# Restrict the DeltaNet output normalisation to the live columns of each chunk

A Trainium2 kernel in raw Bass, reviewed for correctness before it was run.

## The reference

~~~python
import jax, jax.numpy as jnp
from jax import lax
import numpy as np
D_MODEL = 2048
BATCH = 1
SEQ = 512
DEPTH = 1
DEC_BATCH = 1
DEC_SEQ = 32
PAST_LEN = 512
CHUNK = 64
D_MIX = D_MODEL
POOL_WIDTH = D_MIX // 2
POOL_WINDOWS = (2, 4, 8, 16)
POOL_GROUP = POOL_WIDTH // len(POOL_WINDOWS)
POOL_HIST = max(POOL_WINDOWS) - 1
DN_WIDTH = D_MIX - POOL_WIDTH
DN_HEAD_DIM = 128
DN_HEADS = DN_WIDTH // DN_HEAD_DIM
CONV_WIDTH = 4
CONV_HIST = CONV_WIDTH - 1
IN_PROJ = POOL_WIDTH + 3 * DN_WIDTH + 2 * DN_HEADS + DN_WIDTH
N_MEM = 256
MEM_HEADS = 4
MEM_HEAD_DIM = D_MODEL // MEM_HEADS
PEER_HEADS = 8
N_KEYS = 128
N_EXPERTS = N_KEYS * N_KEYS
PEER_QUERY = 256
PEER_HALF = PEER_QUERY // 2
PEER_TOPK = 16
PEER_BLOCK = 128
EPS = 1e-6
kernel_name = "streaming_pool_deltanet_peer_step"
def _rmsnorm(x, g):
    xf = x.astype(jnp.float32)
    y = xf * lax.rsqrt(jnp.mean(xf * xf, axis=-1, keepdims=True) + EPS)
    return (y * g.astype(jnp.float32)).astype(x.dtype)
def _l2norm(x):
    xf = x.astype(jnp.float32)
    return xf * lax.rsqrt(jnp.sum(xf * xf, axis=-1, keepdims=True) + EPS)
def _pool_mixer(u, hist, w_pool, pool_scale, start):
    L = u.shape[1]
    u_ext = jnp.concatenate([hist.astype(u.dtype), u], axis=1)
    cs = jnp.pad(jnp.cumsum(u_ext.astype(jnp.float32), axis=1), ((0, 0), (1, 0), (0, 0)))
    end = cs[:, POOL_HIST + 1:POOL_HIST + 1 + L]
    pos = start + jnp.arange(L, dtype=jnp.int32)
    outs = []
    for gi, w in enumerate(POOL_WINDOWS):
        sl = slice(gi * POOL_GROUP, (gi + 1) * POOL_GROUP)
        wsum = end[..., sl] - cs[:, POOL_HIST + 1 - w:POOL_HIST + 1 - w + L, sl]
        count = jnp.minimum(pos + 1, w).astype(jnp.float32)
        mix = wsum / count[None, :, None] - u[..., sl].astype(jnp.float32)
        outs.append(jnp.einsum('blc,cd->bld', mix.astype(u.dtype), w_pool[gi]))
    out = jnp.concatenate(outs, axis=-1) * pool_scale
    return out, u_ext[:, -POOL_HIST:]
def _short_conv(hist, xin, w):
    L = xin.shape[1]
    ext = jnp.concatenate([hist.astype(xin.dtype), xin], axis=1)
    out = ext[:, 0:L] * w[0]
    for i in range(1, CONV_WIDTH):
        out = out + ext[:, i:i + L] * w[i]
    return jax.nn.silu(out), ext[:, -CONV_HIST:]
def _gated_delta_chunked(q, k, v, g, beta, S0):
    B, L, H, d = q.shape
    n = L // CHUNK
    def to_chunks(t):
        t = t.reshape((B, n, CHUNK, H) + t.shape[3:])
        return jnp.moveaxis(t, 3, 1)
    q, k, v, g, beta = (to_chunks(t) for t in (q, k, v, g, beta))
    gam = jnp.cumsum(g, axis=-1)
    tril = jnp.tril(jnp.ones((CHUNK, CHUNK), bool))
    strict = jnp.tril(jnp.ones((CHUNK, CHUNK), bool), -1)
    decay = jnp.exp(jnp.where(tril, gam[..., :, None] - gam[..., None, :], -jnp.inf))
    kb = k * beta[..., None]
    A = jnp.where(strict, jnp.einsum('bhntd,bhnsd->bhnts', kb, k) * decay, 0.0)
    lhs = A + jnp.eye(CHUNK, dtype=A.dtype)
    rhs = jnp.concatenate([v * beta[..., None], kb * jnp.exp(gam)[..., None]], axis=-1)
    sol = lax.linalg.triangular_solve(lhs, rhs, left_side=True, lower=True)
    u_val, w_k = sol[..., :d], sol[..., d:]
    att = jnp.einsum('bhntd,bhnsd->bhnts', q, k) * decay
    q_dec = q * jnp.exp(gam)[..., None]
    k_dec = k * jnp.exp(gam[..., -1:] - gam)[..., None]
    g_last = jnp.exp(gam[..., -1])
    xs = tuple(jnp.moveaxis(t, 2, 0) for t in (u_val, w_k, att, q_dec, k_dec, g_last))
    def step(S, inp):
        uc, wc, ac, qc, kc, gc = inp
        v_new = uc - jnp.einsum('bhtk,bhkv->bhtv', wc, S)
        o = jnp.einsum('bhtk,bhkv->bhtv', qc, S) + jnp.einsum('bhts,bhsv->bhtv', ac, v_new)
        S = S * gc[..., None, None] + jnp.einsum('bhtk,bhtv->bhkv', kc, v_new)
        return S, o
    S, o = lax.scan(step, S0, xs)
    o = jnp.moveaxis(o, 0, 2).reshape(B, H, L, d)
    return jnp.moveaxis(o, 1, 2), S
def _deltanet_mixer(qkv, a, b, z, conv_hist, S0, conv_w, a_log, dt_bias, norm_dn):
    B, L, _ = qkv.shape
    c, new_conv = _short_conv(conv_hist, qkv, conv_w)
    q, k, v = jnp.split(c, 3, axis=-1)
    shp = (B, L, DN_HEADS, DN_HEAD_DIM)
    q = _l2norm(q.reshape(shp)) * (DN_HEAD_DIM ** -0.5)
    k = _l2norm(k.reshape(shp))
    v = v.reshape(shp).astype(jnp.float32)
    beta = jax.nn.sigmoid(b.astype(jnp.float32))
    g = -jnp.exp(a_log.astype(jnp.float32)) * jax.nn.softplus(a.astype(jnp.float32) + dt_bias.astype(jnp.float32))
    pad = (-L) % CHUNK
    if pad:
        p4 = ((0, 0), (0, pad), (0, 0), (0, 0))
        p3 = ((0, 0), (0, pad), (0, 0))
        q, k, v = jnp.pad(q, p4), jnp.pad(k, p4), jnp.pad(v, p4)
        g, beta = jnp.pad(g, p3), jnp.pad(beta, p3)
    o, S = _gated_delta_chunked(q, k, v, g, beta, S0.astype(jnp.float32))
    o = o[:, :L]
    o = _rmsnorm(o, norm_dn) * jax.nn.silu(z.reshape(shp).astype(jnp.float32))
    return o.reshape(B, L, DN_WIDTH).astype(qkv.dtype), new_conv, S.astype(S0.dtype)
def _mem_kv(mem, norm_mem, w_mk, w_mv):
    B, M, _ = mem.shape
    m = _rmsnorm(mem, norm_mem)
    k = jnp.einsum('bmd,de->bme', m, w_mk).reshape(B, M, MEM_HEADS, MEM_HEAD_DIM)
    v = jnp.einsum('bmd,de->bme', m, w_mv).reshape(B, M, MEM_HEADS, MEM_HEAD_DIM)
    return k, v
def _mem_attend(h, mk, mv, w_mq, w_mo):
    B, L, _ = h.shape
    q = jnp.einsum('bld,de->ble', h, w_mq).reshape(B, L, MEM_HEADS, MEM_HEAD_DIM)
    s = jnp.einsum('blhd,bmhd->bhlm', q, mk).astype(jnp.float32) * (MEM_HEAD_DIM ** -0.5)
    p = jax.nn.softmax(s, axis=-1).astype(mv.dtype)
    o = jnp.einsum('bhlm,bmhd->blhd', p, mv).reshape(B, L, D_MODEL)
    return jnp.einsum('bld,de->ble', o, w_mo)
def _peer(h, w_pq, sub_keys, u_experts, v_experts):
    B, L, D = h.shape
    t = h.reshape(-1, D)
    T = t.shape[0]
    pad = (-T) % PEER_BLOCK
    t = jnp.pad(t, ((0, pad), (0, 0))).reshape(-1, PEER_BLOCK, D)
    def block(xb):
        qh = jnp.einsum('td,de->te', xb, w_pq).reshape(PEER_BLOCK, PEER_HEADS, 2, PEER_HALF)
        s = jnp.einsum('thcd,hckd->thck', qh, sub_keys).astype(jnp.float32)
        sv, si = lax.top_k(s, PEER_TOPK)
        cand = (sv[:, :, 0, :, None] + sv[:, :, 1, None, :]).reshape(PEER_BLOCK, PEER_HEADS, -1)
        cid = (si[:, :, 0, :, None] * N_KEYS + si[:, :, 1, None, :]).reshape(PEER_BLOCK, PEER_HEADS, -1)
        top_s, top_pos = lax.top_k(cand, PEER_TOPK)
        eid = jnp.take_along_axis(cid, top_pos, axis=-1)
        gate = jax.nn.softmax(top_s, axis=-1)
        ue = u_experts[eid]
        act = jax.nn.gelu(jnp.einsum('thkd,td->thk', ue, xb).astype(jnp.float32), approximate=False)
        coef = (gate * act).astype(xb.dtype)
        ve = v_experts[eid]
        return jnp.einsum('thk,thkd->td', coef, ve)
    out = lax.map(block, t).reshape(-1, D)[:T]
    return out.reshape(B, L, D)
def _layer(x, pool_hist, conv_hist, S0, mem_k, mem_v, start, lw):
    (norm_mix, w_in, w_pool, pool_scale, conv_w, a_log, dt_bias, norm_dn, w_out,
     norm_xattn, w_mq, w_mo, norm_ffn, w_pq, sub_keys, u_experts, v_experts) = lw
    h = _rmsnorm(x, norm_mix)
    proj = jnp.einsum('bld,de->ble', h, w_in)
    off = POOL_WIDTH + 3 * DN_WIDTH
    u_pool = proj[..., :POOL_WIDTH]
    qkv = proj[..., POOL_WIDTH:off]
    a = proj[..., off:off + DN_HEADS]
    b = proj[..., off + DN_HEADS:off + 2 * DN_HEADS]
    z = proj[..., off + 2 * DN_HEADS:]
    pool_out, new_pool = _pool_mixer(u_pool, pool_hist, w_pool, pool_scale, start)
    dn_out, new_conv, new_S = _deltanet_mixer(qkv, a, b, z, conv_hist, S0, conv_w, a_log, dt_bias, norm_dn)
    x = x + jnp.einsum('ble,ed->bld', jnp.concatenate([pool_out, dn_out], axis=-1), w_out)
    x = x + _mem_attend(_rmsnorm(x, norm_xattn), mem_k, mem_v, w_mq, w_mo)
    x = x + _peer(_rmsnorm(x, norm_ffn), w_pq, sub_keys, u_experts, v_experts)
    return x, new_pool, new_conv, new_S
def setup_inputs(seed: int = 0) -> dict:
    key = jax.random.key(seed)
    ks = jax.random.split(key, 32)
    f32 = jnp.float32
    def nrm(k, shape, scale):
        return jax.random.normal(k, shape, f32) * scale
    def gain(k, shape):
        return 1.0 + 0.02 * jax.random.normal(k, shape, f32)
    dt = jnp.exp(jax.random.uniform(ks[20], (DEPTH, DN_HEADS), f32, np.log(1e-3), np.log(1e-1)))
    return {
        "x_prompt": nrm(ks[0], (BATCH, SEQ, D_MODEL), 1.0),
        "mem_prompt": nrm(ks[1], (BATCH, N_MEM, D_MODEL), 1.0),
        "x_sample": nrm(ks[2], (DEC_BATCH, DEC_SEQ, D_MODEL), 1.0),
        "cache_pool": nrm(ks[3], (DEPTH, DEC_BATCH, POOL_HIST, POOL_WIDTH), 1.0),
        "cache_conv": nrm(ks[4], (DEPTH, DEC_BATCH, CONV_HIST, 3 * DN_WIDTH), 1.0),
        "state_dn": nrm(ks[5], (DEPTH, DEC_BATCH, DN_HEADS, DN_HEAD_DIM, DN_HEAD_DIM), 0.1),
        "cache_mem_k": nrm(ks[6], (DEPTH, DEC_BATCH, N_MEM, MEM_HEADS, MEM_HEAD_DIM), 1.0),
        "cache_mem_v": nrm(ks[7], (DEPTH, DEC_BATCH, N_MEM, MEM_HEADS, MEM_HEAD_DIM), 1.0),
        "norm_mix": gain(ks[8], (DEPTH, D_MODEL)),
        "w_in": nrm(ks[9], (DEPTH, D_MODEL, IN_PROJ), D_MODEL ** -0.5),
        "w_pool": nrm(ks[10], (DEPTH, len(POOL_WINDOWS), POOL_GROUP, POOL_GROUP), POOL_GROUP ** -0.5),
        "pool_scale": gain(ks[11], (DEPTH, POOL_WIDTH)),
        "conv_w": nrm(ks[12], (DEPTH, CONV_WIDTH, 3 * DN_WIDTH), CONV_WIDTH ** -0.5),
        "a_log": jnp.log(jax.random.uniform(ks[13], (DEPTH, DN_HEADS), f32, 1.0, 16.0)),
        "dt_bias": dt + jnp.log(-jnp.expm1(-dt)),
        "norm_dn": gain(ks[14], (DEPTH, DN_HEAD_DIM)),
        "w_out": nrm(ks[15], (DEPTH, D_MIX, D_MODEL), D_MIX ** -0.5),
        "norm_xattn": gain(ks[16], (DEPTH, D_MODEL)),
        "norm_mem": gain(ks[17], (DEPTH, D_MODEL)),
        "w_mq": nrm(ks[18], (DEPTH, D_MODEL, D_MODEL), D_MODEL ** -0.5),
        "w_mk": nrm(ks[19], (DEPTH, D_MODEL, D_MODEL), D_MODEL ** -0.5),
        "w_mv": nrm(ks[21], (DEPTH, D_MODEL, D_MODEL), D_MODEL ** -0.5),
        "w_mo": nrm(ks[22], (DEPTH, D_MODEL, D_MODEL), D_MODEL ** -0.5),
        "norm_ffn": gain(ks[23], (DEPTH, D_MODEL)),
        "w_pq": nrm(ks[24], (DEPTH, D_MODEL, PEER_HEADS * PEER_QUERY), D_MODEL ** -0.5),
        "sub_keys": nrm(ks[25], (DEPTH, PEER_HEADS, 2, N_KEYS, PEER_HALF), PEER_HALF ** -0.5),
        "u_experts": nrm(ks[26], (DEPTH, N_EXPERTS, D_MODEL), D_MODEL ** -0.5),
        "v_experts": nrm(ks[27], (DEPTH, N_EXPERTS, D_MODEL), PEER_HEADS ** -0.5),
        "norm_final": gain(ks[28], (D_MODEL,)),
    }
def reference(x_prompt, mem_prompt, x_sample, cache_pool, cache_conv, state_dn, cache_mem_k, cache_mem_v,
              norm_mix, w_in, w_pool, pool_scale, conv_w, a_log, dt_bias, norm_dn, w_out,
              norm_xattn, norm_mem, w_mq, w_mk, w_mv, w_mo,
              norm_ffn, w_pq, sub_keys, u_experts, v_experts, norm_final):
    xp, xs = x_prompt, x_sample
    Bp = x_prompt.shape[0]
    pool_p, conv_p, dn_p, mk_p, mv_p = [], [], [], [], []
    pool_s, conv_s, dn_s = [], [], []
    for l in range(DEPTH):
        lw = (norm_mix[l], w_in[l], w_pool[l], pool_scale[l], conv_w[l], a_log[l], dt_bias[l], norm_dn[l],
              w_out[l], norm_xattn[l], w_mq[l], w_mo[l], norm_ffn[l], w_pq[l], sub_keys[l],
              u_experts[l], v_experts[l])
        mk, mv = _mem_kv(mem_prompt, norm_mem[l], w_mk[l], w_mv[l])
        zp = jnp.zeros((Bp, POOL_HIST, POOL_WIDTH), xp.dtype)
        zc = jnp.zeros((Bp, CONV_HIST, 3 * DN_WIDTH), xp.dtype)
        zs = jnp.zeros((Bp, DN_HEADS, DN_HEAD_DIM, DN_HEAD_DIM), xp.dtype)
        xp, np_, nc_, ns_ = _layer(xp, zp, zc, zs, mk, mv, 0, lw)
        pool_p.append(np_); conv_p.append(nc_); dn_p.append(ns_); mk_p.append(mk); mv_p.append(mv)
        xs, np2, nc2, ns2 = _layer(xs, cache_pool[l], cache_conv[l], state_dn[l],
                                   cache_mem_k[l], cache_mem_v[l], PAST_LEN, lw)
        pool_s.append(np2); conv_s.append(nc2); dn_s.append(ns2)
    y_prompt = _rmsnorm(xp, norm_final)
    y_sample = _rmsnorm(xs, norm_final)
    return (y_prompt, y_sample,
            jnp.stack(pool_p), jnp.stack(conv_p), jnp.stack(dn_p), jnp.stack(mk_p), jnp.stack(mv_p),
            jnp.stack(pool_s), jnp.stack(conv_s), jnp.stack(dn_s))
_drawn_inputs = setup_inputs
def setup_inputs(seed=0):
    import zlib
    import numpy as np
    out = dict(_drawn_inputs(seed))
    spreads = {}
    factors = {'pool_scale': 3.142,
     'norm_dn': 3.977,
     'norm_xattn': 8.0,
     'norm_mem': 2.838,
     'norm_final': 7.468,
     'norm_ffn': 6.23}
    for name, (base, spread) in spreads.items():
        noise = np.random.default_rng([zlib.crc32(name.encode()), seed]).standard_normal(out[name].shape)
        drawn = base * np.exp(spread * noise) if base else spread * noise
        out[name] = __import__('jax').numpy.asarray(drawn.astype(out[name].dtype))
    for name, factor in factors.items():
        out[name] = (out[name] * factor).astype(out[name].dtype)
    return out
~~~

## The kernel before

This version passed the check below.

Parts that the change does not touch are left out, as marked.

~~~python
from contextlib import ExitStack
import numpy as np
import concourse.bass as bass
from concourse import mybir
F32 = mybir.dt.float32
F32R = mybir.dt.float32r
U32 = mybir.dt.uint32
ALU = mybir.AluOpType
ACT = mybir.ActivationFunctionType
AX_X = mybir.AxisListType.X
P = 128
D = 2048
KT = D // P
TP, TS = 512, 32
T = TP + TS
HALF = T // 2
NCH = 5
TPAD = NCH * P
M = 256
EPS = 1e-6
HEADS = 8
LEVELS = 7
MH, MHT = 4, 4
MEM_SCALE = float(MHT * P) ** -0.5
TOPK = 16
GRP = 4
NGRP = P // GRP
LOWEST = -3.0e38
PRIME = 1
# ... lines 30 to 41 left out
UNITS = V0 + P
Z_AT, AB_AT, POOL_AT, QKV_AT = (u - Z0 for u in (Z0, AB0, POOL0, QKV0))
MK_AT = OUT0 - Z0
AHEAD = 8
BEHIND = 4
FILL_AT = MK_AT + AHEAD
FILL = 6
TC = 32
V_MIX, V_XATTN, V_MEM, V_FFN, V_FINAL = (16 * i for i in range(5))
V_POOL = 80
V_CONV = V_POOL + 8
V_DN = V_CONV + 96
V_EPS = V_DN + 1
V_ALOG = V_EPS + 1
V_DT = V_ALOG + 8
NV = V_DT + 8
C_ID = 0
C_ONE = C_ID + P
C_CUM = C_ONE + P
C_LEV = C_CUM + P
C_IOTA = C_LEV + LEVELS * P
C_CNT = C_IOTA + P
C_VALID = C_CNT + 64
NC = C_VALID + NCH * HEADS
# ... lines 66 to 92 left out
def build(nc, a):
    es = ExitStack()
    def sem(name):
        return es.enter_context(nc.semaphore(name))
# ... lines 97 to 110 left out
    XR = start
    HR = XR + 4 * KT * T
    RR = HR + 8 * KT * T
    CR = RR + 6 * 4 * KT * P
    WR = -(-(CR + 4 * (NC + NV + 4 * NCH * HEADS) + 256) // 64) * 64
    W_SIZE = nc.sbuf_usable_end - WR
    NR_SIZE = 8 * 4 * T
    NR = (nc.sbuf_usable_end - NR_SIZE) // 64 * 64
    H_SIZE = 8 * KT * T
# ... lines 120 to 141 left out
    pu = es.enter_context(nc.psum_tensor("pu", [P, 2, 2, 512], F32))
    pm = es.enter_context(nc.psum_tensor("pm", [P, 2, 2, 512], F32))
    SLOT = [t[:, s].rearrange("p b n -> p (b n)") for t in (pu, pm) for s in (0, 1)]
# ... lines 145 to 147 left out
    qkv_s = nc.dram_tensor("qkv_s", (24, P, TPAD), F32, kind="Internal").ap()
    q_s = nc.dram_tensor("q_s", (KT, P, TPAD), F32, kind="Internal").ap()
    z_s = nc.dram_tensor("z_s", (P, 8, T), F32, kind="Internal").ap()
    pooled_s = nc.dram_tensor("pooled_s", (P, 8, T), F32, kind="Internal").ap()
    x_s = nc.dram_tensor("x_s", (P, KT, T), F32, kind="Internal").ap()
    h_s = nc.dram_tensor("h_s", (P, P, T), F32, kind="Internal").ap()
    gate_s = nc.dram_tensor("gate_s", (NGRP, P, T * GRP), F32, kind="Internal").ap()
# ... lines 155 to 172 left out
    def split_lo(eng, u, slot, how=None):
        eng.wait_ge(hi_ready, u + 1)
        (how or nc.vector).tensor_tensor(wlo[:, slot], raw[:, slot], whi[:, slot].bitcast(F32), ALU.subtract).then_inc(lo_ready, 1)
    def products(outs, terms, first=True, last=True, before=None, after=None, step=None):
        for n, (wh, wl, xs) in enumerate(terms):
            if before:
# ... lines 179 to 219 left out
    def act_square(act, src, k, s, n, base):
        act.wait_ge(squares_summed, (k - s) + (base + PRIME))
        nc.scalar.activation(squares[:, s, 0:n], row(src, k), ACT.Square).then_inc(squared, 1)
    def sum_squares(eng, k, s, n, base, how=None):
        eng.wait_ge(squared, k + (base + 1))
# ... lines 225 to 235 left out
    with nc.Block() as block:
        @block.sync
        def _(sp):
            sp.dma_start(vecs[:], a["vecs"]).then_inc(vecs_loaded, 16)
            for j in range(4):
                if j % 2 == 0:
# ... lines 242 to 251 left out
    class Norm:
# ... lines 253 to 258 left out
        def act(self, act):
# ... lines 260 to 263 left out
            act.wait_ge(scale_logged, 5)
            nc.scalar.activation(rinv[:, 0:self.n], rinv[:, 0:self.n], ACT.Exp, scale=-0.5).then_inc(scale_ready, 1)
        def dve(self, dve):
            dve.wait_ge(scale_ready, 5)
# ... lines 268 to 280 left out
    CL = 3 + TP + 3 + TS
# ... lines 282 to 286 left out
    PH = 15
    PL = PH + TP + PH + TS
# ... lines 289 to 300 left out
    NG = NCH * HEADS
# ... lines 302 to 307 left out
    with nc.Block() as block:
# ... lines 309 to 316 left out
        def _(pe):
# ... lines 318 to 323 left out
            pe.wait_ge(set_loaded, 16)
            unit_product(pe, Z_AT, 0, before=lambda k: pe.wait_ge(next_lo, k + 1))
            unit_product(pe, Z_AT + 1, 1, before=total)
            with pe.Fori(1, 4) as i:
# ... lines 328 to 331 left out
        def _(act):
# ... lines 333 to 341 left out
            for j in range(4):
                act.wait_ge(x_loaded[j], 16)
                for k in range(4 * j, 4 * j + 4):
                    nc.scalar.activation(xhi[:, k], x[:, k], ACT.Copy, scale=gain(k)).then_inc(next_hi, 1)
                for k in range(4 * j, 4 * j + 4):
                    act_square(act, x, k, k % 2, T, 0)
# ... lines 348 to 353 left out
            act.wait_ge(scale_logged, 1)
            nc.scalar.activation(scale, scale, ACT.Exp, scale=-0.5).then_inc(scale_ready, 1)
            ahead(0, 1)
            gated(0, 0)
# ... lines 358 to 363 left out
        def _(dve):
# ... lines 365 to 367 left out
            def scaled_z(i, s):
                u, slot, _ = unit(Z_AT, i, s)
                finished(dve, u + 1)
                nc.vector.tensor_tensor(in_two(z_in[s]), both(slot), in_two(scale), ALU.mult).then_inc(psum_free, 1)
            split_lo(dve, 0, 0)
            dve.wait_ge(squares_summed, PRIME)
# ... lines 374 to 424 left out
    def act_decays(act):
        act.wait_ge(g_chain, 4)
        nc.scalar.activation(gt[2][:], gt[1][:], ACT.Exp).then_inc(g_act, 1)
        act.wait_ge(g_act, 1)
        nc.scalar.activation(gt[3][:], gt[2][:], ACT.Ln, bias=1.0).then_inc(g_act, 1)
        nc.scalar.activation(gt[5][:, 0:HEADS], vecs[:, V_ALOG:V_ALOG + HEADS], ACT.Exp)
        nc.scalar.activation(beta[:].rearrange("p (c h) -> p c h", c=NCH), ab[:, :, 8:16], ACT.Sigmoid).then_inc(g_act, 1)
    with nc.Block() as block:
# ... lines 433 to 450 left out
        def _(pe):
            unit_product(pe, AB_AT, AB_AT % 2)
            for g in range(5):
                if g < 4:
                    for s in (0, 1):
# ... lines 456 to 462 left out
                        elif (g, s) == (0, 1):
                            pe.wait_ge(decay_ready, 1)
                            nc.tensor.matmul(pm[:, 1, 0, 0:NG], cum, gcol[:], start=True, stop=True).then_inc(decay_summed, 1)
                g -= 1
                if g < 0:
# ... lines 468 to 481 left out
        def _(act):
            split_hi(act, POOL_AT % 2, POOL_AT // 2 + 1, AB_AT)
            for g in range(5):
# ... lines 485 to 495 left out
                for d in (0, 1) if g >= 0 else ():
                    act.wait_ge(mixed, 2 * g + d + 1)
                    scale = vecs[:, V_POOL + 2 * g + d:V_POOL + 2 * g + d + 1]
                    nc.scalar.activation(in_two(cat[:, 2 * g + d]), pm[:, d, :, 0:HALF], ACT.Copy, scale=scale).then_inc(mixed_out, 1)
        @block.vector
        def _(dve):
# ... lines 502 to 510 left out
            for g in range(4):
                for s in (0, 1):
# ... lines 513 to 520 left out
                    nc.vector.tensor_copy(e[:, S0 - PH:S0], phist[:, j])
                    nc.vector.tensor_tensor(e[:, S0:PL], out[:, 1, TP - HALF:HALF], scale[:, TP:T], ALU.mult).then_inc(psum_free, 1)
                    taken(dve, POOL_AT + j)
                    cur = e
# ... lines 525 to 550 left out
    def act_qkv(act, u, slot, i, s):
# ... lines 552 to 554 left out
        nc.scalar.activation(convd[:, s, 0:TP], acc[3][:, 0:TP], ACT.Silu)
        nc.scalar.activation(convd[:, s, TP:T], acc[3][:, TP + 3:TP + 3 + TS], ACT.Silu).then_inc(silu_done, 1)
    def pool_qkv(pool, u, slot, i, s):
        j = 2 * i + s
# ... lines 559 to 593 left out
    MEM_TILES = {18: range(0, 4), 19: range(4, 7), 20: range(7, 10), 21: range(10, 13), 22: range(13, 16), 23: ()}
    k_stored = [primed["k_stored0"], primed["k_stored1"]]
    HALF_WAY = KT // 2
    LAST = 11
    with nc.Block() as block:
# ... lines 599 to 623 left out
        def _(pe):
            def total(k):
                if k == KT // 2:
                    pe.wait_ge(mem_summed, KT + 2)
                    nc.tensor.matmul(pm[:, 0, 0, 0:M], ones, mem_sum[:], start=True, stop=True).then_inc(total_ready, 1)
            with pe.Fori(0, HALF_WAY) as i:
                for s in (0, 1):
# ... lines 631 to 646 left out
        def _(act):
# ... lines 648 to 653 left out
            with act.Fori(0, HALF_WAY) as i:
                for s in (0, 1):
                    project(i, s)
                    act.wait_ge(mem_summed, 2 * i + (s + 1))
                    nc.scalar.activation(mem_squares[:, s], row(mem, 2 * i + s), ACT.Square).then_inc(mem_squared, 1)
            for s in (0, 1):
                project(HALF_WAY, s)
            act.wait_ge(total_ready, 2)
            nc.scalar.activation(mem_scale[:], pm[:, 0, 0, 0:M], ACT.Ln, scale=1.0 / D, bias=vecs[:, V_EPS:V_EPS + 1]).then_inc(scale_logged, 1)
            act.wait_ge(scale_logged, 2)
            nc.scalar.activation(mem_scale[:], mem_scale[:], ACT.Exp, scale=-0.5).then_inc(scale_ready, 1)
            act.wait_ge(cat_parked, 32)
            for i in range(HALF_WAY + 1, LAST + 1):
                for s in (0, 1):
                    project(i, s)
                    for k in MEM_TILES[2 * i + s]:
                        act.wait_ge(mem_scaled, k + 1)
                        nc.scalar.copy(memhi[:, k], mem[:, k]).then_inc(mem_hi, 1)
            for n in range(BEHIND):
                u, s = MK_AT + n, n % 2
                split_hi(act, (u + 1) % 2, (u + 1) // 2 + 1, u)
                finished(act, u + 1)
                act.wait_ge(k_stored[s], 16 * (n // 2) + PRIME)
                nc.scalar.copy(k_out[:, s], pu[:, u % 2, 0, 0:M]).then_inc(psum_free, 1)
        @block.vector
        def _(dve):
            def project(i, s):
# ... lines 681 to 683 left out
                dve_qkv(dve, u, slot, i, s)
            nc.vector.tensor_copy(scale_kept[:], scale).then_inc(scale_copied, 1)
            nc.vector.memset(mem_sum[:], 0.0).then_inc(mem_summed, 2)
            dve.wait_ge(scale_copied, 1)
# ... lines 688 to 696 left out
            for i in range(HALF_WAY + 1, LAST + 1):
                for s in (0, 1):
                    for k in MEM_TILES[2 * i + s]:
                        nc.vector.scalar_tensor_tensor(mem[:, k], mem[:, k], vecs[:, V_MEM + k:V_MEM + k + 1], mem_scale[:], ALU.mult, ALU.mult).then_inc(mem_scaled, 1)
                    project(i, s)
                    for k in MEM_TILES[2 * i + s]:
# ... lines 703 to 713 left out
    S_sample = deltanet(nc, es, sem, region, a, dict(
        s_stored=s_stored,
        HR=HR, H_SIZE=H_SIZE, WR=WR, W_SIZE=W_SIZE, consts=consts, vecs=vecs, gcol=gcol, beta=beta, gcum=gcum, egcum=egcum, cat=cat,
        SLOT=SLOT, qkv_s=qkv_s, ident=ident, ones=ones, cum=cum, primed=primed,
# ... lines 718 to 720 left out
    class Split:
        cat_hi = sem("cat_hi")
        cat_lo = [sem("cat_lo0"), sem("cat_lo1")]
        def sp(self, sp):
            sp.dma_start(a["dn_sample"].rearrange("h p n -> p h n"), S_sample[:]).then_inc(s_stored, 16)
            for j in range(4):
                for s in (0, 1):
# ... lines 728 to 735 left out
        def act(self, act):
            with act.Fori(0, KT) as k:
                nc.scalar.copy(row(xhi, k), row(cat, k)).then_inc(self.cat_hi, 1)
        def lower(self, eng, how, s):
            with eng.Fori(0, KT // 2) as i:
# ... lines 741 to 755 left out
    def residual_and_projection(run, base, gain, split=None, first_head=None, renormalise=False):
# ... lines 757 to 760 left out
        LAST = KT // 2 - 1
# ... lines 762 to 764 left out
        with nc.Block() as block:
# ... lines 766 to 792 left out
            def _(act):
# ... lines 794 to 800 left out
                def upper(k):
                    nc.scalar.activation(xhi[:, k], x[:, k], ACT.Copy, scale=column(k)).then_inc(next_hi, 1)
                if split:
                    split.act(act)
# ... lines 805 to 824 left out
                act.wait_ge(scale_logged, run + 3)
                nc.scalar.activation(rinv[:], rinv[:], ACT.Exp, scale=-0.5).then_inc(scale_ready, 1)
                project(0, 1)
                with act.Fori(1, LAST) as i:
# ... lines 829 to 832 left out
                if renormalise:
                    for k in range(KT):
# ... lines 835 to 838 left out
                        else:
                            finished(act, base2 + KT)
                        nc.scalar.copy(xhi[:, k], normal(k)).then_inc(renormed_hi, 1)
            @block.vector
            def _(dve):
# ... lines 844 to 879 left out
                def rescale(out, k):
                    nc.vector.scalar_tensor_tensor(out, row(x, k), vecs[:, bass.ds(k + gain, 1)], rinv[:], ALU.mult, ALU.mult).then_inc(rescaled, 1)
                with dve.Fori(1, LAST) as i:
                    for s in (0, 1):
# ... lines 884 to 938 left out
    STRETCH = 8
    ROUTED = NCH * STRETCH
    TCH = T // TC
    CHUNK_UNITS = 4
    TABLED = ROUTED + CHUNK_UNITS * TCH
# ... lines 944 to 1082 left out
    ROUTE_LINKS = 23
    QUADS = TC // 4
# ... lines 1085 to 1127 left out
    with nc.Block() as block:
# ... lines 1129 to 1184 left out
        def _(act):
            with act.Fori(0, NCH) as t:
                for m in range(STRETCH):
                    hidden_act(act, 0, STRETCH, t, m)
                    if m == STRETCH - 2:
                        act.wait_ge(less_max, t + 1)
                        nc.scalar.activation(ex[:], v2[:], ACT.Exp).then_inc(exped, 1)
            with act.Fori(0, (P - ROUTED) // 2) as i:
                for m in (0, 1):
# ... lines 1194 to 1213 left out
    VU = KT // 4
# ... lines 1215 to 1228 left out
    def act_coef(act, g, s, q):
        act.wait_ge(coef_ready, g * GRP + (q + 1))
        nc.scalar.copy(chi[s][:, q], coef[:, q]).then_inc(chi_ready, 1)
    def out_slot(d):
        return (pu, pm)[d // 2][:, (1 - d) % 2]
# ... lines 1234 to 1326 left out
def deltanet(nc, es, sem, region, a, m):
    consts, vecs, SLOT, cat, ident, ones, cum = (m[k] for k in ("consts", "vecs", "SLOT", "cat", "ident", "ones", "cum"))
    beta, gcol, gcum, egcum, qkv_s, primed = (m[k] for k in ("beta", "gcol", "gcum", "egcum", "qkv_s", "primed"))
    HP = [HEADS, P]
    HH = HEADS // 2
    pw = region(m["WR"], m["W_SIZE"])
    ph = region(m["HR"], m["H_SIZE"])
    qc, kc, vc = (pw(n, HP) for n in ("qc", "kc", "vc"))
    qn, kn, qdec, grows, egam = (pw(n, HP) for n in ("qn", "kn", "qdec", "grows", "egam"))
    vnat, kdec, resid = (pw(n, HP) for n in ("vnat", "kdec", "resid"))
    S_sample_at = m["WR"] + 11 * 4 * HEADS * P
    S_sample = pw("S_sample", HP)
    v_out = region(S_sample_at, 4 * HEADS * P)("v_out", [2, 512])
    glast, kscale = pw("glast", [HEADS]), pw("kscale", [HEADS])
    dA, dB, A, att, attm = (ph(n, HP) for n in ("dA", "dB", "A", "att", "attm"))
    Tn, Tt, half, vnew, S_prompt, Sd, o, zc = (ph(n, HP) for n in ("Tn", "Tt", "halfp", "vnew", "S_prompt", "Sd", "o", "zc"))
    L = ph("L", HP)
    sq = ph("sq", HP)
    rr = ph("rr", HP)
    heads = [slice(0, HH), slice(HH, HEADS)]
    flat = lambda t, b: t[:, heads[b]].rearrange("p h n -> p (h n)")
    bank = lambda s, b: SLOT[s][:, 512 * b:512 * b + 512]
    psum = lambda s: SLOT[s].rearrange("p (h n) -> p h n", n=P)
    bc_in = lambda ap: ap.unsqueeze(2).broadcast_to([P, HH, P])
    bc_h = lambda ap: ap.unsqueeze(1).broadcast_to([P, HH, P])
    names = ("loaded gamma gam_taken diffs exps sq_q sq_k ssq ssk ln_q ln_k rk normed scores decayed turned "
             "v_turned att_done kdec_done vnat_done level_l level_p level_pc level_x level_t ks resid_done vn vn_copied qdec_done outs sqo sso "
             "ro s_loaded spread chain_d z_loaded cat_back v_first_half").split()
    q = {n: sem("dn_" + n) for n in names}
    s_stored = m["s_stored"]
    load_unit, split_hi, split_lo, finished, products = (m[k] for k in ("load_unit", "split_hi", "split_lo", "finished", "products"))
    lo_ready, psum_free, tiles_done = m["lo_ready"], m["psum_free"], m["tiles_done"]
    whi, wlo, memhi, memlo, k_out = (m[k] for k in ("whi", "wlo", "memhi", "memlo", "k_out"))
    k_stored, v_stored, o_stored = [primed["k_stored0"], primed["k_stored1"]], primed["v_stored"], primed["o_stored"]
    out_s = nc.dram_tensor("out_s", (P, HEADS, TP), F32, kind="Internal").ap()
    sso_read, s_updated, cat_done = primed["sso_read"], primed["s_updated"], primed["cat_done"]
    A_, B_, C_, D_ = range(4)
    def ready(eng, name, c, b):
        eng.wait_ge(q[name], c * 2 + (b + 1))
    def level(eng, name, c, l, b):
        eng.wait_ge(q[name], c * (2 * LEVELS) + (2 * l + b + 1))
    def part(ap, l, side):
        return ap.rearrange("p (m two s) -> p m two s", two=2, s=1 << l)[:, :, side]
# ... lines 1370 to 1381 left out
    def fill_fills(c, p):
        return c * (FILL // 2) + ((FILL_AT + p) // 2 + 1)
    def pe_key(u, slot, bank, steps):
        return products([bank], [(whi[:, slot, k], wlo[:, slot, k], [(memhi[:, k], memlo[:, k])]) for k in steps],
                        first=steps[0] == 0, last=steps[-1] == KT - 1)
# ... lines 1387 to 1409 left out
    def act_key_out(act, u, s, stored):
        finished(act, u + 1)
        act.wait_ge(k_stored[s], 16 * stored + PRIME)
        nc.scalar.copy(k_out[:, s], bank(B_, s)[:, 0:M]).then_inc(psum_free, 1)
    def act_fill(act, c, l):
        if l == 4:
            finished(act, fill_unit(c, 4))
            nc.scalar.copy(v_out[:, 1], bank(B_, 1)).then_inc(psum_free, 2)
        if 1 <= l <= 5:
            act_fill_split(act, c, l + 1)
        if l == 3:
            act.wait_ge(q["v_first_half"], c + 1)
            act.wait_ge(v_stored, 16 * c + PRIME)
            nc.scalar.copy(v_out[:, 0], bank(B_, 0)).then_inc(psum_free, 2)
        if l in (5, 6):
            act_key_out(act, fill_unit(c, l - 1), l - 5, c + AHEAD // 2)
# ... lines 1426 to 1432 left out
    def pe_sum_squares(pe, c, t, squares_of, out):
        for b in (0, 1):
            ready(pe, squares_of, c, b)
            nc.tensor.matmul(bank(C_, b), ones, flat(t, b), start=True, stop=True).then_inc(q[out], 1)
    def pe_gamma(pe, c):
        pe.wait_ge(q["spread"], c + 1)
        for b in (0, 1):
            ready(pe, "ln_k", c, b)
            for h in heads_of(b):
                ins = nc.tensor.matmul(psum(C_)[:, h], grows[:, h], cum, start=True, stop=True)
            ins.then_inc(q["gamma"], 1)
    def pe_ahead(pe, c, l, first=False):
        if l == 3:
            if not first:
                ready(pe, "resid_done", c - 1, 1)
            pe_sum_squares(pe, c, sq, "sq_q", "ssq")
        elif l == 4:
            for b in (0, 1):
                ready(pe, "ln_q", c, b)
            pe_sum_squares(pe, c, rr, "sq_k", "ssk")
        elif l == 5:
            pe_gamma(pe, c)
    def pe_chunk(pe, c, levels, ahead, S):
        pe.wait_ge(s_updated, c * 2 + PRIME)
        for b in (0, 1):
            ready(pe, "normed", c, b)
            for h in heads_of(b):
                nc.tensor.matmul(psum(D_)[:, h], kn[:, h], kn[:, h], start=True, stop=True)
            for h in heads_of(b):
                ins = nc.tensor.matmul(psum(A_)[:, h], kn[:, h], qn[:, h], start=True, stop=True)
            ins.then_inc(q["scores"], 1)
        if ahead:
            pe_fill(pe, c, 0)
        pe.wait_ge(sso_read, c + PRIME)
        for b in (0, 1):
            ready(pe, "exps", c, b)
            for h in heads_of(b):
                ins = nc.tensor.transpose(psum(C_)[:, h], vc[:, h], ident)
            ins.then_inc(q["v_turned"], 1)
        for b in (0, 1):
            ready(pe, "decayed", c, b)
# ... lines 1474 to 1489 left out
        for l in range(1, levels):
# ... lines 1491 to 1503 left out
            for b in (0, 1):
                pe.wait_ge(q["level_pc"], c * (2 * LEVELS - 2) + (2 * l + b - 1))
                for h in heads_of(b):
                    ins = nc.tensor.matmul(joined(h, l, 0), Tn[:, h], part(half[:, h], l, 1), start=True, stop=True)
# ... lines 1508 to 1510 left out
                ins.then_inc(q["level_x"], 1)
        for b in (0, 1):
            ready(pe, "resid_done", c, b)
            level(pe, "level_t", c, levels - 1, b)
            for h in heads_of(b):
                ins = nc.tensor.matmul(psum(D_)[:, h], Tt[:, h], resid[:, h], start=True, stop=True)
            ins.then_inc(q["vn"], 1)
        for b in (0, 1):
            ready(pe, "vn_copied", c, b)
            ready(pe, "qdec_done", c, b)
            for h in heads_of(b):
                nc.tensor.matmul(psum(A_)[:, h], S[:, h], qdec[:, h], start=True, stop=False)
                nc.tensor.matmul(psum(A_)[:, h], vnew[:, h], attm[:, h], start=False, stop=True)
            for h in heads_of(b):
                ins = nc.tensor.matmul(psum(D_)[:, h], kdec[:, h], vnew[:, h], start=True, stop=True)
            ins.then_inc(q["outs"], 1)
        for b in (0, 1):
            ready(pe, "sqo", c, b)
            nc.tensor.matmul(bank(C_, b), ones, flat(sq, b), start=True, stop=True).then_inc(q["sso"], 1)
    eps = vecs[:, V_EPS:V_EPS + 1]
    def act_square(c, src, dst, name):
        for b in (0, 1):
            nc.scalar.activation(flat(dst, b), flat(src, b), ACT.Square).then_inc(q[name], 1)
    def act_ln(act, c, t, sums, name):
        for b in (0, 1):
            ready(act, sums, c, b)
            nc.scalar.activation(flat(t, b), bank(C_, b), ACT.Ln, bias=eps).then_inc(q[name], 1)
    def act_rsqrt(act, c, b):
        ready(act, "ln_q", c, b)
        ready(act, "ln_k", c, b)
        nc.scalar.activation(flat(sq, b), flat(sq, b), ACT.Exp, scale=-0.5)
        nc.scalar.activation(flat(rr, b), flat(rr, b), ACT.Exp, scale=-0.5).then_inc(q["rk"], 1)
    def act_decays(act, c, b):
        ready(act, "diffs", c, b)
        nc.scalar.activation(flat(egam, b), bank(C_, b), ACT.Exp)
        nc.scalar.activation(flat(dA, b), flat(dA, b), ACT.Exp, scale=-1.0)
        nc.scalar.activation(flat(dB, b), flat(dB, b), ACT.Exp)
        nc.scalar.activation(kscale[:, heads[b]], glast[:, heads[b]], ACT.Exp).then_inc(q["exps"], 1)
    def act_ahead(act, c, l, b):
        if (l, b) == (2, 0):
            act.wait_ge(q["loaded"], c * 48 + 48)
            act_square(c, qc, sq, "sq_q")
        elif (l, b) == (2, 1):
            act_square(c, kc, rr, "sq_k")
        elif (l, b) == (3, 1):
            act_ln(act, c, sq, "ssq", "ln_q")
        elif (l, b) == (4, 1):
            act_ln(act, c, rr, "ssk", "ln_k")
        elif l == 5:
            act_rsqrt(act, c, b)
    def act_chunk(act, c, levels, ahead):
        for b in (0, 1):
            ready(act, "v_turned", c, b)
            nc.scalar.copy(flat(vnat, b), bank(C_, b)).then_inc(q["vnat_done"], 1)
        if ahead:
            act_fill_split(act, c, 1)
        for l in range(1, levels):
            for b in (0, 1):
                if (l, b) == (2, 0):
                    act.wait_ge(cat_done, c * 2 + PRIME)
                if ahead:
                    act_ahead(act, c + 1, l, b)
            if ahead:
                act_fill(act, c, l)
        for b in (0, 1):
            ready(act, "vn", c, b)
            nc.scalar.copy(flat(vnew, b), bank(D_, b)).then_inc(q["vn_copied"], 1)
        if ahead:
            for b in (0, 1):
                ready(act, "normed", c + 1, b)
                ready(act, "qdec_done", c, b)
                act_decays(act, c + 1, b)
        act.wait_ge(o_stored, 16 * c + PRIME)
        for b in (0, 1):
            ready(act, "outs", c, b)
            nc.scalar.copy(flat(o, b), bank(A_, b))
            nc.scalar.activation(flat(sq, b), bank(A_, b), ACT.Square).then_inc(q["sqo"], 1)
        for b in (0, 1):
            ready(act, "sso", c, b)
            ins = nc.scalar.activation(flat(rr, b), bank(C_, b), ACT.Ln, scale=1.0 / P, bias=eps)
        ins.then_inc(sso_read, 1)
        act.wait_ge(sso_read, c + (1 + PRIME))
        for b in (0, 1):
            nc.scalar.activation(flat(rr, b), flat(rr, b), ACT.Exp, scale=-0.5).then_inc(q["ro"], 1)
    tt = nc.vector.tensor_tensor
    cols = lambda t, c, b: t[:, bass.ds(c * HEADS + HH * b, HH)]
    def dve_diffs(dve, c, b):
        hs = heads[b]
        ready(dve, "gamma", c, b)
        tt(dA[:, hs], psum(C_)[:, hs], bc_in(cols(gcum, c, b)), ALU.subtract)
        tt(glast[:, hs], psum(C_)[:, hs, P - 1], cols(gcum, c, b), ALU.subtract)
        tt(dB[:, hs], psum(C_)[:, hs], bc_in(cols(gcum, c, b)), ALU.subtract).then_inc(q["gam_taken"], 1)
        ready(dve, "gam_taken", c, b)
        nc.vector.tensor_scalar(flat(dA, b), flat(dA, b), 0.0, None, ALU.max)
        nc.vector.tensor_scalar(flat(dB, b), flat(dB, b), 0.0, None, ALU.min).then_inc(q["diffs"], 1)
    def dve_normalise(dve, c):
        for b in (0, 1):
            ready(dve, "rk", c, b)
            nc.vector.scalar_tensor_tensor(flat(qn, b), flat(qc, b), float(P) ** -0.5, flat(sq, b), ALU.mult, ALU.mult)
            tt(flat(kn, b), flat(kc, b), flat(rr, b), ALU.mult).then_inc(q["normed"], 1)
    def dve_chunk(dve, c, chain, levels, width, ahead, S):
        for b in (0, 1):
# ... lines 1613 to 1615 left out
            ready(dve, "exps", c, b)
            tt(flat(A, b), flat(A, b), flat(dA, b), ALU.mult).then_inc(q["decayed"], 1)
        for b in (0, 1):
            tt(flat(att, b), bank(A_, b), flat(dB, b), ALU.mult).then_inc(q["att_done"], 1)
        for b in (0, 1):
            hs = heads[b]
            ready(dve, "turned", c, b)
            tt(kdec[:, hs], psum(D_)[:, hs], bc_in(kscale[:, hs]), ALU.mult).then_inc(q["kdec_done"], 1)
        for b in (0, 1):
            level(dve, "level_x", c, 0, b)
            tt(Tt[:, heads[b]], bc_h(ident), psum(A_)[:, heads[b]], ALU.subtract).then_inc(q["level_t"], 1)
        if ahead:
            dve_fill_split(dve, c, 1)
        for b in (0, 1):
            tt(Tn[:, heads[b]], bc_h(ident), L[:, heads[b]], ALU.subtract)
        for l in range(1, levels):
            for b in (0, 1):
                dve.wait_ge(q["level_p"], c * (2 * LEVELS - 2) + (2 * l + b - 1))
                tt(half[:, heads[b]], psum(D_)[:, heads[b]], bc_h(consts[:, C_LEV + l * P:C_LEV + (l + 1) * P]), ALU.mult).then_inc(q["level_pc"], 1)
            for b in (0, 1):
                hs = heads[b]
# ... lines 1637 to 1650 left out
                tt(resid[:, hs], resid[:, hs], bc_in(cols(beta, c, b)), ALU.mult).then_inc(q["resid_done"], 1)
                chain.link(tt(Sd[:, hs], S[:, hs], bc_in(egam[:, hs, P - 1]), ALU.mult))
            if l == 3:
                for b in (0, 1):
                    ready(dve, "att_done", c, b)
                    tt(attm[:, heads[b]], att[:, heads[b]], bc_h(cum), ALU.mult)
            if ahead and l == 5:
                dve_diffs(dve, c + 1, 0)
        if ahead:
            for b in (0, 1):
                ready(dve, "qdec_done", c, b)
            dve_normalise(dve, c + 1)
            dve_diffs(dve, c + 1, 1)
        for b in (0, 1):
            ready(dve, "outs", c, b)
            tt(flat(S, b), flat(Sd, b), bank(D_, b), ALU.add).then_inc(s_updated, 1)
        for b in (0, 1):
            ready(dve, "ro", c, b)
            chain.link(nc.vector.scalar_tensor_tensor(flat(o, b), flat(o, b), vecs[:, V_DN:V_DN + 1], flat(rr, b), ALU.mult, ALU.mult))
            hs = heads[b]
            if b == 0:
                dve.wait_ge(q["z_loaded"], 16 * c + 16)
                if not ahead:
                    dve.wait_ge(tiles_done, OUT0 - Z0 + PRIME)
                    for s in (0, 1):
                        dve.wait_ge(k_stored[s], 16 * KT // 2 + PRIME)
            to = o[:, hs] if ahead else cat[:, HEADS + HH * b:HEADS + HH * b + HH, TP:T]
            tt(to, o[:, hs, 0:width], zc[:, hs, 0:width], ALU.mult).then_inc(cat_done, 1)
    def pool_spread(pool, c):
        nc.gpsimd.tensor_tensor(grows[:], ones.unsqueeze(1).broadcast_to([P, HEADS, P]),
                                gcol[:, bass.ds(c * HEADS, HEADS)].unsqueeze(2).broadcast_to([P, HEADS, P]), ALU.mult).then_inc(q["spread"], 1)
    def pool_chunk(pool, c, ahead):
        for b in (0, 1):
            hs = heads[b]
            ready(pool, "decayed", c, b)
            nc.gpsimd.tensor_tensor(L[:, hs], A[:, hs], bc_h(consts[:, C_LEV:C_LEV + P]), ALU.mult).then_inc(q["level_l"], 1)
        pool.wait_ge(q["level_p"], c * (2 * LEVELS - 2) + 4)
        for b in (0, 1):
            nc.gpsimd.tensor_tensor(flat(qdec, b), flat(qn, b), flat(egam, b), ALU.mult).then_inc(q["qdec_done"], 1)
        if ahead:
            ready(pool, "gamma", c, 1)
# ... lines 1692 to 1694 left out
    with nc.Block() as block:
        @block.sync
        def _(sp):
            def load_z(c, width):
                z_s = m["z_s"]
                sp.dma_start(zc[:, :, 0:width], z_s[:, :, bass.ds(c * P, width)]).then_inc(q["z_loaded"], 16)
            def store_key(u, s, index):
                sp.wait_ge(psum_free, u + 3)
                sp.dma_start(a["mkT"][bass.ds(index, 1)].rearrange("k p n -> (k p) n"), k_out[:, s]).then_inc(k_stored[s], 16)
            def chunk(c, last):
# ... lines 1705 to 1716 left out
                if last:
                    sp.wait_ge(v_stored, 16 * sample + PRIME)
                    sp.dma_start(S_sample[:], a["state"].rearrange("h p n -> p h n")).then_inc(q["s_loaded"], 16)
                sp.wait_ge(cat_done, 2 * c + (2 + PRIME))
                sp.dma_start(out_s[:, :, bass.ds(c * P, P)], o[:]).then_inc(o_stored, 16)
# ... lines 1722 to 1733 left out
            for s in (0, 1):
                sp.wait_ge(k_stored[s], 16 * KT // 2 + PRIME)
            sp.wait_ge(o_stored, 16 * sample + PRIME)
            sp.dma_start(cat[:, 0:8], m["pooled_s"]).then_inc(q["cat_back"], 16)
            sp.dma_start(cat[:, 8:16, 0:TP], out_s).then_inc(q["cat_back"], 16)
            sp.wait_ge(s_updated, 2 * sample + PRIME)
            sp.dma_start(a["dn_prompt"].rearrange("h p n -> p h n"), S_prompt[:]).then_inc(s_stored, 16)
            sp.wait_ge(s_stored, 16)
            sp.wait_ge(q["cat_back"], 32)
        @block.tensor
        def _(pe):
            for n in range(BEHIND, AHEAD):
                u = MK_AT + n
                pe.wait_ge(lo_ready, u + 1)
                pe.wait_ge(psum_free, u + 1)
                pe_key(u, u % 2, bank(B_, n % 2)[:, 0:M], range(KT)).then_inc(tiles_done, 1)
                if n > BEHIND:
                    pe_ahead(pe, 0, n - BEHIND + 2, first=True)
            with pe.Fori(0, sample) as c:
                pe_chunk(pe, c, LEVELS, True, S_prompt)
            pe_chunk(pe, sample, sample_levels, False, S_sample)
        @block.scalar
        def _(act):
            for n in range(BEHIND, AHEAD):
                u = MK_AT + n
                split_hi(act, (u + 1) % 2, (u + 1) // 2 + 1, u)
                for b in (0, 1):
                    act_ahead(act, 0, n - BEHIND + 2, b)
                act_key_out(act, u, n % 2, n // 2)
            for b in (0, 1):
                act_decays(act, 0, b)
            with act.Fori(0, sample) as c:
                act_chunk(act, c, LEVELS, True)
            act_chunk(act, sample, sample_levels, False)
        @block.vector
        def _(dve):
            def chunk(c, *rest):
                chain = Chain(dve, q["chain_d"])
                chain.enter(c, 10)
                dve_chunk(dve, c, chain, *rest)
                assert chain.n == 10, chain.n
            nc.vector.memset(S_prompt[:], 0.0)
            dve.wait_ge(q["loaded"], 48)
            for n in range(BEHIND, AHEAD):
                u = MK_AT + n
                split_lo(dve, u + 1, (u + 1) % 2)
            dve_normalise(dve, 0)
            for b in (0, 1):
                dve_diffs(dve, 0, b)
            with dve.Fori(0, sample) as c:
                chunk(c, LEVELS, P, True, S_prompt)
            dve.wait_ge(q["s_loaded"], 16)
# ... lines 1786 to 1793 left out
def attention(nc, sem, region, a, m):
# ... lines 1795 to 1828 left out
    def attend():
        with nc.Block() as block:
# ... lines 1831 to 1894 left out
            def _(act):
# ... lines 1896 to 1902 left out
                for n, (h, t0, w, tiles, kk, vv) in enumerate(jobs):
                    act.wait_ge(q["turned"], n + 1)
                    nc.scalar.copy(pT[:, :, 0:tiles * w], pu[:, 0, :, 0:tiles * w]).then_inc(q["copied"], 1)
                    if n + 1 < len(jobs):
                        exponentials(n + 1)
                    for j in range(MHT):
                        o = n * MHT + j
                        act.wait_ge(q["pv"], o + 1)
                        nc.scalar.copy(xhi[:, MHT * h + j, t0:t0 + tiles * w], pu[:, 1, o % 2, 0:tiles * w]).then_inc(q["out_hi"], 1)
    return first_head, attend
def _tiles(a):
# ... lines 1914 to 1918 left out
def kernel(**inputs):
# ... lines 1920 to 1965 left out
    a = {k: nc.dram_tensor(k, v.shape, F32, kind="ExternalInput").ap() for k, v in ins.items()}
    a.update({k: nc.dram_tensor(k, s, F32, kind="ExternalOutput").ap() for k, s in outs.items()})
# ... lines 1968 to 1978 left out
~~~

## The change

The last DeltaNet chunk holds the 32 sample tokens, but its output tail (copy, square, sum over partitions, Ln, Exp and gain) ran on all 128 columns of every head. A helper `only(t, b, width)` selects the first `width` columns of each of the four heads in a half. `pe_chunk` and `act_chunk` now take `width`, as `dve_chunk` already did. Prompt chunks pass `P` and keep their work; the sample chunk passes `TS` and does a quarter of it on TensorE, ScalarE and VectorE.

~~~diff
--- before.py
+++ after.py
@@ -1344,8 +1344,9 @@
     sq = ph("sq", HP)
     rr = ph("rr", HP)
     heads = [slice(0, HH), slice(HH, HEADS)]
     flat = lambda t, b: t[:, heads[b]].rearrange("p h n -> p (h n)")
+    only = lambda t, b, width: t[:, heads[b], 0:width]
     bank = lambda s, b: SLOT[s][:, 512 * b:512 * b + 512]
     psum = lambda s: SLOT[s].rearrange("p (h n) -> p h n", n=P)
     bc_in = lambda ap: ap.unsqueeze(2).broadcast_to([P, HH, P])
     bc_h = lambda ap: ap.unsqueeze(1).broadcast_to([P, HH, P])
@@ -1451,9 +1452,9 @@
                 ready(pe, "ln_q", c, b)
             pe_sum_squares(pe, c, rr, "sq_k", "ssk")
         elif l == 5:
             pe_gamma(pe, c)
-    def pe_chunk(pe, c, levels, ahead, S):
+    def pe_chunk(pe, c, levels, width, ahead, S):
         pe.wait_ge(s_updated, c * 2 + PRIME)
         for b in (0, 1):
             ready(pe, "normed", c, b)
             for h in heads_of(b):
@@ -1525,9 +1526,9 @@
                 ins = nc.tensor.matmul(psum(D_)[:, h], kdec[:, h], vnew[:, h], start=True, stop=True)
             ins.then_inc(q["outs"], 1)
         for b in (0, 1):
             ready(pe, "sqo", c, b)
-            nc.tensor.matmul(bank(C_, b), ones, flat(sq, b), start=True, stop=True).then_inc(q["sso"], 1)
+            nc.tensor.matmul(only(psum(C_), b, width), ones, only(sq, b, width), start=True, stop=True).then_inc(q["sso"], 1)
     eps = vecs[:, V_EPS:V_EPS + 1]
     def act_square(c, src, dst, name):
         for b in (0, 1):
             nc.scalar.activation(flat(dst, b), flat(src, b), ACT.Square).then_inc(q[name], 1)
@@ -1557,9 +1558,9 @@
         elif (l, b) == (4, 1):
             act_ln(act, c, rr, "ssk", "ln_k")
         elif l == 5:
             act_rsqrt(act, c, b)
-    def act_chunk(act, c, levels, ahead):
+    def act_chunk(act, c, levels, width, ahead):
         for b in (0, 1):
             ready(act, "v_turned", c, b)
             nc.scalar.copy(flat(vnat, b), bank(C_, b)).then_inc(q["vnat_done"], 1)
         if ahead:
@@ -1582,17 +1583,17 @@
                 act_decays(act, c + 1, b)
         act.wait_ge(o_stored, 16 * c + PRIME)
         for b in (0, 1):
             ready(act, "outs", c, b)
-            nc.scalar.copy(flat(o, b), bank(A_, b))
-            nc.scalar.activation(flat(sq, b), bank(A_, b), ACT.Square).then_inc(q["sqo"], 1)
+            nc.scalar.copy(only(o, b, width), only(psum(A_), b, width))
+            nc.scalar.activation(only(sq, b, width), only(psum(A_), b, width), ACT.Square).then_inc(q["sqo"], 1)
         for b in (0, 1):
             ready(act, "sso", c, b)
-            ins = nc.scalar.activation(flat(rr, b), bank(C_, b), ACT.Ln, scale=1.0 / P, bias=eps)
+            ins = nc.scalar.activation(only(rr, b, width), only(psum(C_), b, width), ACT.Ln, scale=1.0 / P, bias=eps)
         ins.then_inc(sso_read, 1)
         act.wait_ge(sso_read, c + (1 + PRIME))
         for b in (0, 1):
-            nc.scalar.activation(flat(rr, b), flat(rr, b), ACT.Exp, scale=-0.5).then_inc(q["ro"], 1)
+            nc.scalar.activation(only(rr, b, width), only(rr, b, width), ACT.Exp, scale=-0.5).then_inc(q["ro"], 1)
     tt = nc.vector.tensor_tensor
     cols = lambda t, c, b: t[:, bass.ds(c * HEADS + HH * b, HH)]
     def dve_diffs(dve, c, b):
         hs = heads[b]
@@ -1665,9 +1666,9 @@
             ready(dve, "outs", c, b)
             tt(flat(S, b), flat(Sd, b), bank(D_, b), ALU.add).then_inc(s_updated, 1)
         for b in (0, 1):
             ready(dve, "ro", c, b)
-            chain.link(nc.vector.scalar_tensor_tensor(flat(o, b), flat(o, b), vecs[:, V_DN:V_DN + 1], flat(rr, b), ALU.mult, ALU.mult))
+            chain.link(nc.vector.scalar_tensor_tensor(only(o, b, width), only(o, b, width), vecs[:, V_DN:V_DN + 1], only(rr, b, width), ALU.mult, ALU.mult))
             hs = heads[b]
             if b == 0:
                 dve.wait_ge(q["z_loaded"], 16 * c + 16)
                 if not ahead:
@@ -1749,10 +1750,10 @@
                 pe_key(u, u % 2, bank(B_, n % 2)[:, 0:M], range(KT)).then_inc(tiles_done, 1)
                 if n > BEHIND:
                     pe_ahead(pe, 0, n - BEHIND + 2, first=True)
             with pe.Fori(0, sample) as c:
-                pe_chunk(pe, c, LEVELS, True, S_prompt)
-            pe_chunk(pe, sample, sample_levels, False, S_sample)
+                pe_chunk(pe, c, LEVELS, P, True, S_prompt)
+            pe_chunk(pe, sample, sample_levels, TS, False, S_sample)
         @block.scalar
         def _(act):
             for n in range(BEHIND, AHEAD):
                 u = MK_AT + n
@@ -1762,10 +1763,10 @@
                 act_key_out(act, u, n % 2, n // 2)
             for b in (0, 1):
                 act_decays(act, 0, b)
             with act.Fori(0, sample) as c:
-                act_chunk(act, c, LEVELS, True)
-            act_chunk(act, sample, sample_levels, False)
+                act_chunk(act, c, LEVELS, P, True)
+            act_chunk(act, sample, sample_levels, TS, False)
         @block.vector
         def _(dve):
             def chunk(c, *rest):
                 chain = Chain(dve, q["chain_d"])
~~~

## The check

The check is the build for the chip, then a run in the instruction-level simulator with its race detector on. The run must end, and the outputs must be finite and agree with the reference within bounds. The ways it can end:

A. it passes
B. a data race: two accesses to the same memory (SBUF, PSUM or DRAM) that nothing orders, a PSUM bank conflict among them
C. a semaphore race: a wait that different increments can meet, or an increment or clear that is not ordered with a wait and can change what the wait sees
D. deadlock or hang: instructions wait on each other for ever, whether the build finds the cycle, the simulator stops, or the run times out
E. NaN or inf turns up in an output or on the way
F. wrong values: finite, but they differ from the reference by more than the check allows
G. a read of memory that was never written or still holds another tile's data, or an access out of bounds
H. the build refuses the kernel: no space, an operand or instruction that the hardware rules do not allow, or a check of the builder such as low-precision accumulation
I. the chip stops the program with an error

## The review, before the run

**Columns written against columns read (highest risk).** In the sample chunk `o`, `sq`, `rr` and the C_ banks now receive columns 0:32 of each head only.
- ScalarE writes `only(o, b, width)` and `only(sq, b, width)`.
- TensorE reads `only(sq, b, width)` and writes `only(psum(C_), b, width)`.
- The Ln reads exactly that slice and fills `only(rr, b, width)`. The Exp and the VectorE gain step use the same slice.
- The final product reads `o[:, hs, 0:width]` and writes `cat[..., TP:T]`, which is 32 columns. So the `width` that VectorE receives for this chunk must be `TS`, although its call line is not shown.

No consumer reads wider than its producer.

**The full-width read of `o`.** The store `out_s[:, :, bass.ds(c * P, P)], o[:]` reads all 128 columns. `out_s` has `TP` = 512 columns, so it serves the four prompt chunks only, and those still write full width. The closing wait `o_stored, 16 * sample + PRIME` agrees with four stores. The sample result goes to `cat` directly.

**`sq` and `rr` shared with the look-ahead.** Both hold q/k square sums for chunk c+1 before the output tail reuses them. Their full-width users (`act_square`, `pe_sum_squares`, `act_ln`, `act_rsqrt`, `dve_normalise`) still use `flat`. For the sample chunk they run inside the previous trip. In that trip ScalarE waits on `normed` c+1 before it overwrites `sq`. No look-ahead follows the sample chunk, so stale columns 32:128 reach nobody.

**PSUM geometry.** `psum(C_)[:, heads[b], 0:32]` starts at column 512·b and ends before 512·b + 416. It stays inside one 2 KiB bank, and the matmul has 4·32 = 128 columns. With `width = P` it covers the same 512 columns in the same order as `bank(C_, b)`.

The Trainium skill's PSUM page says a first matmul clears the written bits of the whole bank in the quadrants it touches. Columns 32:128 of each head therefore lose their bits while keeping old data. Nothing accumulates there (`start=True, stop=True`), and the Ln does not read them.

**Operand shapes.** Output and moving operand are both [128, 4, width]. Strided multi-dimensional matmul operands already occur, as in `part(half[:, h], l, 1)`. ScalarE already takes 3-D PSUM inputs, as in `pm[:, d, :, 0:HALF]`. The in-place VectorE `scalar_tensor_tensor` uses identical patterns for its output and first input. All operands start at partition 0, so no quadrant mismatch arises. Dtypes are unchanged.

**Semaphores.** No increment or wait is added or removed.
- Per chunk the tail still gives `sqo` 2, `sso` 2, `sso_read` 1, `ro` 2 and `cat_done` 2.
- The second Ln still carries `then_inc(sso_read, 1)`, and its wait is still `c + (1 + PRIME)`.
- The two chain links in the tail remain, so `assert chain.n == 10` holds.

**Races.** Every changed access covers the same bytes as before or a subset, behind the same waits. TensorE writes C_ after `sqo`, ScalarE reads after `sso`, VectorE reads `o` and `rr` after `ro`. A subset cannot create a new overlap. The strided extents of b = 0 and b = 1 stay in separate halves even if taken as bounding ranges.

**Call sites.** Both `pe_chunk` calls and both `act_chunk` calls are updated in the new order: levels, width, ahead, S and levels, width, ahead. `dve_chunk` keeps its signature.

**Numerics.** The sum of squares runs over partitions, one column at a time, so dropping padded tokens does not alter live ones. The 1/P scale is over the head dimension and rightly unchanged.

**Least trusted place.** The matmul `only(psum(C_), b, width), ones, only(sq, b, width)` is one instruction whose strided form depends on builder acceptance. Existing strided matmuls close that doubt for the moving operand.

Chances: A 95%, B 1%, C 0.5%, D 0.5%, E 0.5%, F 0.5%, G 1%, H 1%, I 0%.

Forecast: A.

## The result

The version passed the check. It also gave the right result on a Trainium2 chip.

## An earlier try

An earlier version of this change failed with a data race:

~~~text
PsumBankConflict: PSUM bank conflict (core 0): PE WRITE(pu) and the earlier Activation READ(pu) both use PSUM bank 1, partitions 0-31, and nothing orders them: the earlier instruction is Activation instruction #254 and engine PE is only synchronized with Activation instructions through #253. Two engines may not access one 2048-byte PSUM bank within the same 32-partition quadrant at the same time, reads included and whether or not their bytes overlap (here partitions 0-127 on Activation and 0-127 on PE): the bank is one single-ported RAM per partition and the hardware does not arbitrate. On trn2 the NEFF runs to completion and NRT reports TRAINIUM_NC_ERROR_TYPE_PSUM_COLLISION (NRT_EXEC_COMPLETED_WITH_ERR, code 1004), a colliding read can return corrupted data and a colliding Activation or DVE write is mostly dropped; measured for every pairing of a PE write, an Activation read or write and a DVE read or write in one block, clean across quadrants and across banks. Order the two with a semaphore wait, or put them on different banks. (neuron-cc's scheduler fences such pairs, in a pass concourse does not run; Tile serializes the accesses to each PSUM bank.)
[cut]
~~~

From that version to this one:

~~~diff
--- before.py
+++ after.py
@@ -1578,20 +1578,20 @@
             nc.scalar.copy(flat(vnew, b), bank(D_, b)).then_inc(q["vn_copied"], 1)
         if ahead:
             for b in (0, 1):
                 ready(act, "normed", c + 1, b)
                 ready(act, "qdec_done", c, b)
                 act_decays(act, c + 1, b)
         act.wait_ge(o_stored, 16 * c + PRIME)
         for b in (0, 1):
             ready(act, "outs", c, b)
+            nc.scalar.copy(only(o, b, width), only(psum(A_), b, width))
             nc.scalar.activation(only(sq, b, width), only(psum(A_), b, width), ACT.Square).then_inc(q["sqo"], 1)
-            nc.scalar.copy(only(o, b, width), only(psum(A_), b, width))
         for b in (0, 1):
             ready(act, "sso", c, b)
             ins = nc.scalar.activation(only(rr, b, width), only(psum(C_), b, width), ACT.Ln, scale=1.0 / P, bias=eps)
         ins.then_inc(sso_read, 1)
         act.wait_ge(sso_read, c + (1 + PRIME))
         for b in (0, 1):
             nc.scalar.activation(only(rr, b, width), only(rr, b, width), ACT.Exp, scale=-0.5).then_inc(q["ro"], 1)
     tt = nc.vector.tensor_tensor
     cols = lambda t, c, b: t[:, bass.ds(c * HEADS + HH * b, HH)]
~~~

## Which parts matter

Each of these was run through the same check:

- the change without its part at lines 1586 to 1594 (from `nc.scalar.copy(flat(o, b), bank(A_, b))`) of the kernel before: produced NaN or inf ("NonfiniteError: dt.float32@pm_set:[[2048, 128], [1, 512]]_acted has 6282 nan elements, 9.5855712890625%")

## Why

**Columns.** In the sample chunk the tail now moves only columns 0:32 of each head, and no reader is left wider than its writer:
- `only(sq, b, width)` is written by the Square and read by the matmul.
- The matmul writes `only(psum(C_), b, width)`, and the Ln reads the same slice.
- The Ln and the Exp fill `only(rr, b, width)`, which the VectorE gain step reads together with `only(o, b, width)`.
- The last product already read `o[:, hs, 0:width]`.

Prompt chunks pass `P`, so their slices cover the same bytes as before.

The run without the part at lines 1586 to 1594 shows what a mismatch costs. There TensorE writes 32 columns per head, but the copy, Square, Ln and Exp stay full width. The tool reports 6282 NaN elements in `pm_set:[[2048, 128], [1, 512]]_acted`. C_ is `SLOT[2]`, which is `pm[:, 0]`. The message prints no start offset; if the pattern starts at 0, it is `bank(C_, 0)`, the input of the first Ln.

The stale columns 32:128 hold what TensorE last left in C_. The last printed write that names C_ before the sum matmul is the transpose of `vc`, with tokens on partitions. If only the 32 sample tokens are non-zero there, 32 × 4 × 96 = 12288 stale elements have a sign. 6282 is 51 percent of them, and the logarithm of a negative value is NaN. This count fits, but some writes are in lines left out, so the exact source of the stale values is not proved.

**Release of the A_ banks.** `psum(A_)` is `pu[:, 0]`, banks 0 and 1 of `pu`. Two ScalarE instructions read each half: the copy into `o` and the Square into `sq`. Only the Square carries `then_inc(q["sqo"], 1)`. Because the copy stands first in ScalarE's order, the `sqo` count also covers the copy. TensorE waits `ready(pe, "sqo", c, b)` before its sum matmul, so it is past both reads when it later writes A_ again, with the scores of the next chunk.

The earlier try put the copy after the Square. The detector then reported `PE WRITE(pu)` against an earlier `Activation READ(pu)` on PSUM bank 1. The reader was instruction #254, while TensorE was synchronized only "through #253". That fits the swapped order: for b = 1 the Square signals, and the copy follows it unsignalled. The copy for b = 0 precedes the Square for b = 1, so the second `sqo` count covers it, and bank 0 is not the one named.

At the next chunk the scores matmul waits on `s_updated` and `normed`, and neither comes after that copy. The wait `sso_read, c + PRIME`, which would cover it, stands later, before the transposes into C_. The trip of the conflict is not printed. The diff from that try to this one is only the swap back, so the order of these two lines decides.

**`o`, `sq` and `rr`.** VectorE reads `o` and `rr` after `ro`, which the Exp raises after the copy in either order. In the printed prompt path ScalarE waits for `normed` of the next chunk before it reuses `sq`. The full-width store `o[:]` serves the prompt chunks, and the sample result goes to `cat`.

**Not settled.** Leaving out only the matmul part, only the VectorE part or only the Exp was not run. The gain in time is not shown.

## On a chip

The simulator pass left open whether hardware would agree, and the result shows that it did: the version gave the right output on a Trainium2 chip. One right run does not by itself prove the PSUM ordering, since the Trainium skill's PSUM page says the hardware does not arbitrate collisions and that reads near the edge of an overlap can go wrong without an error. The ordering therefore rests on the copy standing before the signalling Square in the code, and on the race detector finding nothing.

## The review in hindsight

The forecast was right. The deciding steps were "No consumer reads wider than its producer" and "Every changed access covers the same bytes as before or a subset, behind the same waits." The run with the ScalarE part left full width shows why the first matters, since stale columns of C_ then reach the Ln and give NaN. The second holds because the order of the copy and the Square was left as it was.

There is one real gap. The race paragraph lists C_, `o` and `rr` but never A_, the bank pair that two ScalarE instructions read under one signal. It does not say that `sqo` sits on the second read, nor that the next chunk's scores matmul writes A_ behind `s_updated`, `normed` and the earlier `sqo`, ahead of the `sso_read` wait. That was the place where an earlier try failed. The subset argument covers it for this version, but would not have flagged a swap of the two lines.

The review put its least trust in builder acceptance of the strided matmul. The runs point instead to the order of the two A_ reads and to the matching widths, which the review had marked as its highest risk.

## What to carry to other kernels

When several instructions of one engine read a PSUM bank and only one of them raises the semaphore that lets another engine write it again, check that no read of that bank follows the signalling instruction; swapping two independent-looking reads can turn it into a bank conflict. When a chain is narrowed to its live columns, narrow every producer and consumer together, because a reader left at full width takes stale PSUM data, and a logarithm can turn that into NaN.
